# A change to a kernel

A Trainium2 kernel in raw Bass. Each change is traced through the code before it is run; then its result is given, and at the end why.

## The inputs

From the reference program:

~~~python
D_MODEL = 1024
BATCH = 1
SEQ = 1024
DEPTH = 1
DEC_BATCH = 8
DEC_SEQ = 16
PAST_LEN = 1024
CHUNK = 64
D_RNN = 1024
N_LRU_BLOCKS = 16
LRU_BLOCK = D_RNN // N_LRU_BLOCKS
CONV_W = 4
LRU_C = 8.0
SB_HEADS = 4
SB_HEAD_DIM = 128
SB_WIDTH = SB_HEADS * SB_HEAD_DIM
Q_BLOCK = 128
KEY_BLOCK = 128
ML_HEADS = 4
ML_QK_DIM = 64
ML_V_DIM = 128
ML_QK_WIDTH = ML_HEADS * ML_QK_DIM
ML_V_WIDTH = ML_HEADS * ML_V_DIM
N_BRANCH = 3
N_EXPERTS = 32
TOP_K = 4
D_FF = 512
SWIGLU_LIMIT = 7.0
SWIGLU_ALPHA = 1.702
MAX_GROUP_BLOCK = 1024
D_PLE = 256
DN_ALPHA = (2 * DEPTH) ** 0.25
DN_BETA = (8 * DEPTH) ** -0.25
LN_EPS = 1e-5
IN_WIDTHS = (D_RNN, D_RNN, SB_WIDTH, SB_WIDTH, SB_WIDTH, ML_QK_WIDTH, ML_QK_WIDTH,
             ML_V_WIDTH, ML_V_WIDTH, ML_HEADS, ML_HEADS, N_BRANCH * D_MODEL)
N_IN = sum(IN_WIDTHS)
F_GATE_OFF = sum(IN_WIDTHS[:10])
F32 = jnp.float32
kernel_name = 'hybrid_streaming_encoder_step'
~~~

The reference program's inputs, by name, type and shape:

~~~text
x_prompt: float32 [1, 1024, 1024]
x_sample: float32 [8, 16, 1024]
cache_sb_k: float32 [1, 8, 1024, 4, 128]
cache_sb_v: float32 [1, 8, 1024, 4, 128]
state_conv: float32 [1, 8, 3, 1024]
state_lru: float32 [1, 8, 1024]
state_mlstm_c: float32 [1, 8, 4, 64, 128]
state_mlstm_n: float32 [1, 8, 4, 64]
state_mlstm_m: float32 [1, 8, 4]
p_prompt: float32 [1, 1, 1024, 256]
p_sample: float32 [1, 8, 16, 256]
w_in: float32 [1, 1024, 8200]
b_in: float32 [1, 8200]
conv_w: float32 [1, 4, 1024]
conv_b: float32 [1, 1024]
lru_wr: float32 [1, 16, 64, 64]
lru_br: float32 [1, 1024]
lru_wi: float32 [1, 16, 64, 64]
lru_bi: float32 [1, 1024]
lru_lambda: float32 [1, 1024]
ml_norm_g: float32 [1, 512]
w_pa: float32 [1, 1024, 1024]
w_pb: float32 [1, 512, 1024]
w_pc: float32 [1, 512, 1024]
w_out: float32 [1, 1024, 1024]
ln1_g: float32 [1, 1024]
ln1_b: float32 [1, 1024]
router_w: float32 [1, 1024, 32]
router_b: float32 [1, 32]
exp_w1: float32 [1, 32, 1024, 1024]
exp_b1: float32 [1, 32, 1024]
exp_w2: float32 [1, 32, 512, 1024]
exp_b2: float32 [1, 32, 1024]
ple_w: float32 [1, 256, 1024]
ple_gate_w: float32 [1, 1024, 1024]
ple_gate_b: float32 [1, 1024]
ln2_g: float32 [1, 1024]
ln2_b: float32 [1, 1024]
~~~

## The kernel

This version passes the check below. Parts that the changes do not touch are left out, as marked.

~~~python
from contextlib import ExitStack, contextmanager
import numpy as np
import concourse.bass as bass
from concourse import mybir
F32 = mybir.dt.float32
I32 = mybir.dt.int32
U32 = mybir.dt.uint32
F32R = mybir.dt.float32r
ALU = mybir.AluOpType
ACT = mybir.ActivationFunctionType
AX_X = mybir.AxisListType.X
P = 128
D = 1024
DT = D // P
# ... lines 15 to 17 left out
T = TP + TS
NT = T // P
# ... lines 20 to 28 left out
NE, TOPK, FF = 32, 4, 512
FT = FF // P
PLE = 256
# ... lines 32 to 39 left out
SLOTS = 192
NSLOT = T * TOPK + NE * SLOTS
MAXBLK = NSLOT // SLOTS
PIECES = DT + PLE // P
# ... lines 44 to 46 left out
def stage_semaphores(nc):
    owned = []
    def sem(name):
        owned.append(nc.alloc_semaphore(name))
        return owned[-1]
    yield sem
    nc.clear_and_free_semaphores(owned)
    nc.all_engine_barrier()
def bank_pairs(nc, ctx):
    return [ctx.enter_context(nc.psum_tensor(f"banks{2 * i}_{2 * i + 1}", [P, 2, 512], F32)) for i in range(4)]
class WeightStream:
    RAW, WR = 6, 10
    OFFS = (O_MO, O_MQ, O_MV, O_SK, O_SV, O_SQ)
    def __init__(self, nc, ctx, g):
        self.nc = nc
        self.source = g.w_in[0].rearrange("(k p) n -> p k n", p=P)
        raw = ctx.enter_context(nc.sbuf_tensor("w_stream", [P, self.RAW * 512], F32, side="right"))
        hi = ctx.enter_context(nc.sbuf_tensor("w_stream_high", [P, self.WR * 512], F32R, side="right"))
        lo = ctx.enter_context(nc.sbuf_tensor("w_stream_low", [P, self.WR * 512], F32R, side="right"))
        self.raw, self.hi, self.lo = (t[:].rearrange("p (s n) -> p s n", n=512) for t in (raw, hi, lo))
        self.a_raw, self.a_hi, self.a_lo = (t[:, 0:3 * DT * P].rearrange("p (s k c) -> p s k c", s=3, k=DT)
                                            for t in (raw, hi, lo))
        sem = ctx.enter_context(stage_semaphores(nc))
        self.a_in = [sem(f"a_w_in{i}") for i in range(3)]
        self.a_high = sem("a_w_high")
        self.a_split = sem("a_w_split")
        self.a_done = sem("a_proj_done")
        self.v_in = [sem(f"v_w_in{i}") for i in range(self.RAW)]
        self.v_high = sem("v_w_high")
        self.v_split = sem("v_w_split")
        self.v_free = sem("v_w_free")
        self.m_prod = sem("m_prod")
        self.b_prod = sem("b_prod")
# ... lines 80 to 118 left out
def stage_front(nc, g, x_hi, x_lo, stream):
    with ExitStack() as ctx:
        sem = ctx.enter_context(stage_semaphores(nc))
        x = ctx.enter_context(nc.sbuf_tensor("x_tokens", [P, NT, D], F32))
        rows = ctx.enter_context(nc.sbuf_tensor("vector_rows", [P, P], F32))
# ... lines 124 to 131 left out
        turned = sem("x_turned")
# ... lines 133 to 135 left out
        units = [(i, q) for i in range(NT) for q in range(2)]
# ... lines 137 to 241 left out
def stage_lru(nc, g, x_hi, x_lo, stream):
    order = [("x", 0)] + [piece for m in range(DT) for piece in (("x", m + 1), ("g", m)) if piece[1] < DT]
    at = {piece: n for n, piece in enumerate(order)}
    with ExitStack() as ctx:
        sem = ctx.enter_context(stage_semaphores(nc))
        def sb(name, shape, dt=F32):
            return ctx.enter_context(nc.sbuf_tensor(name, shape, dt))
# ... lines 249 to 392 left out
        def _(act):
# ... lines 394 to 406 left out
            def gate_tanh(m):
                for c, (lo, hi) in enumerate(CHUNKS3):
# ... lines 409 to 413 left out
                    for half in range(2):
                        rows, src = slice(64 * half, 64 * half + 64), slice(64 - 64 * half, 128 - 64 * half)
# ... lines 416 to 555 left out
def stage_ml_project(nc, g, x_hi, x_lo, turn, m, stream):
    NBK, R = 6, 3
# ... lines 558 to 560 left out
    with ExitStack() as ctx:
        sem = ctx.enter_context(stage_semaphores(nc))
        def sb(name, shape, dt=F32):
            return ctx.enter_context(nc.sbuf_tensor(name, shape, dt))
# ... lines 565 to 603 left out
        turned = sem("g_turned")
# ... lines 605 to 907 left out
        sem = ctx.enter_context(stage_semaphores(nc))
        def sb(name, shape, dt=F32):
            return ctx.enter_context(nc.sbuf_tensor(name, shape, dt))
# ... lines 911 to 1033 left out
class CacheRing:
    KR, VR = 4, 4
    def __init__(self, nc, ctx, g):
        self.close = ctx.close
        self.units = [(p, half, par) for p in range(NB // 2) for half in (1, 0) for par in range(2)]
        self.kv = [t[0].rearrange("b (j p) h d -> b p j (h d)", p=P) for t in (g.cache_k, g.cache_v)]
        self.kc = ctx.enter_context(nc.sbuf_tensor("cached_k", [P, self.KR, KB // 2, 512], F32, side="right"))
        self.vc = ctx.enter_context(nc.sbuf_tensor("cached_v", [P, self.VR, KB // 2, 512], F32, side="right"))
        sem = ctx.enter_context(stage_semaphores(nc))
        self.k_in = [sem(f"s_k_in{i}") for i in range(self.KR)]
        self.v_in = [sem(f"s_v_in{i}") for i in range(self.VR)]
# ... lines 1045 to 1057 left out
    units = [(h, qb) for h in range(H) for qb in (4, 3, 5, 2, 6, 1, 7, 0)]
    N, LAG, R, WR = len(units), 3, 4, 4
# ... lines 1060 to 1062 left out
        sem = ctx.enter_context(stage_semaphores(nc))
        def sb(name, shape):
            return ctx.enter_context(nc.sbuf_tensor(name, shape, F32))
# ... lines 1066 to 1176 left out
def stage_sb_sample(nc, g, qT, k_new, v_new, cache):
    G, HALF = NB // 2, KB // 2
    phases = [(p, half) for p in range(G) for half in (1, 0)]
    units = cache.units
    F, U, KR, VR = len(phases), len(units), cache.KR, cache.VR
    HW = HALF * P
    with ExitStack() as ctx:
        sem = ctx.enter_context(stage_semaphores(nc))
        def sb(name, shape):
            return ctx.enter_context(nc.sbuf_tensor(name, shape, F32))
# ... lines 1187 to 1464 left out
def stage_mlstm(nc, g, m, ycT, load_ahead):
    U, S_IN, E_M, G_W = range(4)
    A = HD + 1
    with ExitStack() as ctx:
        sem = ctx.enter_context(stage_semaphores(nc))
        def sb(name, shape):
            return ctx.enter_context(nc.sbuf_tensor(name, shape, F32))
# ... lines 1472 to 1827 left out
class MixInputs:
    def __init__(self, nc, ctx, sem, g):
        def sb(name, shape):
            return ctx.enter_context(nc.sbuf_tensor(name, shape, F32))
        self.g = g
        self.xa = sb("xT_then_yaT_chunk", [P, DT, CHUNK3])
        self.wg, self.wp = sb("w_gates", [P, 2, DT, P]), sb("w_proj", [P, 2, DT, P])
        self.x_in = [sem("x_x_in0"), sem("x_x_in1")]
        self.wg_in = [sem(f"x_wg_in{i}") for i in range(2)]
        self.wp_in = [sem(f"x_wp_in{i}") for i in range(2)]
        self.src = ((g.w_pa, DT, 0), (g.w_pb, H, 0), (g.w_pc, H, H))
# ... lines 1839 to 1858 left out
class OutInputs:
    WR = 3
    def __init__(self, nc, ctx, sem, g):
        self.w = ctx.enter_context(nc.sbuf_tensor("w_out_piece", [P, self.WR, 512], F32, side="right"))
        self.w_in = [sem(f"o_w_in{i}") for i in range(self.WR)]
        self.source = g.w_out[0].rearrange("(k p) n -> p k n", p=P)
# ... lines 1865 to 1868 left out
def stage_mix(nc, g, mixT, yb, yc, early, out_early):
    ORDER = [(r, m) for r in (1, 2, 0) for m in range(DT)]
    C, U = len(CHUNKS3), len(ORDER)
    units = [(c, r, m) for c in range(C) for r, m in ORDER]
    NSET, RING = 4, 3
    with ExitStack() as ctx:
        sem = ctx.enter_context(stage_semaphores(nc))
        def sb(name, shape, dt=F32):
            return ctx.enter_context(nc.sbuf_tensor(name, shape, dt))
# ... lines 1878 to 1888 left out
        x_high = sem("x_x_high")
        x_split = sem("x_x_split")
# ... lines 1891 to 1902 left out
        SRC = early.src
        Y_PARTS = {0: (0, yb, 0), 1: (H, yc, 0), DT: (0, xa, 0), 2 * DT: (H, xa, H)}
# ... lines 1905 to 1924 left out
        def _(pe):
            for n, (c, r, m) in enumerate(units):
# ... lines 1927 to 1938 left out
                _, kn, first = SRC[r]
# ... lines 1940 to 1949 left out
        def _(act):
# ... lines 1951 to 1957 left out
            def y_high_part(n):
                c = n // U
                to, src, first = Y_PARTS[n % U]
# ... lines 1961 to 1993 left out
        def _(dve):
# ... lines 1995 to 1999 left out
            def y_low_part(n):
                c = n // U
                to, src, first = Y_PARTS[n % U]
# ... lines 2003 to 2020 left out
            for n, (c, r, m) in enumerate(units):
# ... lines 2022 to 2030 left out
                first = n % U < DT
# ... lines 2032 to 2042 left out
def stage_out(nc, g, mixT, x1T, early, load_ahead):
    R, WR = 3, OutInputs.WR
    w, w_in = early.w, early.w_in
    pieces = [(half, k) for half in range(2) for k in range(DT)]
    with ExitStack() as ctx:
        sem = ctx.enter_context(stage_semaphores(nc))
        def sb(name, shape, dt=F32):
            return ctx.enter_context(nc.sbuf_tensor(name, shape, dt))
# ... lines 2051 to 2060 left out
        w_split = sem("o_w_split")
# ... lines 2062 to 2077 left out
        turned = sem("o_turned")
# ... lines 2079 to 2083 left out
        def _(sp):
# ... lines 2085 to 2088 left out
            for i in range(NT):
# ... lines 2090 to 2092 left out
                src = xp[i] if i < NT - 1 else g.x_sample.rearrange("b t d -> (b t) d")
                sp.dma_start(x[:, i % R, :], src).then_inc(x_in[i % R], 16)
                if i == 0:
                    for a, v in enumerate((g.ln1_g, g.ln1_b)):
                        sp.dma_start(norm[:, a, :], v.broadcast_to([P, D])).then_inc(norm_in, 16)
# ... lines 2098 to 2100 left out
        def _(pe):
            def turn(i):
# ... lines 2103 to 2106 left out
                for half in range(2):
# ... lines 2108 to 2113 left out
                    last.then_inc(turned, 1)
            for i in range(NT + 2):
                if i < NT:
                    pe.wait_ge(m_split, i + 1)
                    for half in range(2):
# ... lines 2119 to 2122 left out
                        for k in range(DT):
                            if i == 0:
                                pe.wait_ge(w_split, half * DT + k + 1)
# ... lines 2126 to 2133 left out
        def _(dve):
            def mix_low_part(i):
                dve.wait_ge(m_high, i + 1)
                nc.vector.tensor_tensor(m_lo[:, i % 2], mixT[:, :, i * P:(i + 1) * P], m_hi[:, i % 2].bitcast(F32),
                                        ALU.subtract).then_inc(m_split, 1)
            def w_low_part(n):
# ... lines 2140 to 2142 left out
                nc.vector.tensor_tensor(w_lo[:, k, cols], w[:, n % WR, :], w_hi[:, k, cols].bitcast(F32),
                                        ALU.subtract).then_inc(w_split, 1)
# ... lines 2145 to 2176 left out
        def _(act):
            def move(i):
                for half in range(2):
                    n = 2 * i + half
                    act.wait_ge(turned, n + 1)
                    nc.scalar.copy(x1T[:, 4 * half:4 * half + 4, i * P:(i + 1) * P],
                                   g.bank[4 + n % 4][:].rearrange("p (k t) -> p k t", k=4)).then_inc(moved, 1)
            def mix_high_part(i):
                if i >= 2:
                    act.wait_ge(prod, 2 * i - 2)
                nc.scalar.copy(m_hi[:, i % 2], mixT[:, :, i * P:(i + 1) * P]).then_inc(m_high, 1)
            mix_high_part(0)
            for n, (half, k) in enumerate(pieces):
                act.wait_ge(w_in[n % WR], 16 * (n // WR + 1))
                nc.scalar.copy(w_hi[:, k, half * 512:(half + 1) * 512], w[:, n % WR, :]).then_inc(w_high, 1)
            mix_high_part(1)
            for i in range(NT + 1):
# ... lines 2194 to 2203 left out
                if i >= 1:
                    act.dma_start(g.x1_d[(i - 1) * P:i * P, :], x[:, (i - 1) % R, :]).then_inc(x1_out[(i - 1) % R], 16)
# ... lines 2206 to 2209 left out
            act.dma_start(g.x1_d[T:T + 1, :], zero[:]).then_inc(zero_out, 16)
# ... lines 2211 to 2214 left out
        def _(pool):
            pool.memset(zero[:], 0.0).then_inc(zero_ready, 1)
            pool.wait_ge(norm_in, 32)
            for i in range(NT - 1):
                pool.wait_ge(hat_ready, i + 1)
# ... lines 2220 to 2225 stand in the diff
            return ctx.enter_context(nc.sbuf_tensor(name, shape, F32))
        self.g = g
        self.rw, self.rb = sb("router_w_sb", [P, DT, NE]), sb("router_bias", [P, NE])
        self.wr, self.p_tok = sb("ple_w_piece", [P, PIECES, 512]), sb("p_tokens", [P, 3, PLE])
        self.rw_in = sem("t_rw_in")
        self.w_in = [sem(f"t_w_in{i}") for i in range(PIECES)]
        self.p_in = [sem(f"t_p_in{i}") for i in range(3)]
    def load_piece(self, sp, n):
        half, k = n // PIECES, n % PIECES
# ... lines 2235 to 2238 left out
        rows = self.g.p_prompt[0, 0, i * P:(i + 1) * P, :] if i < NT - 1 else self.g.p_sample[0].rearrange(
            "b t d -> (b t) d")
# ... lines 2241 to 2248 left out
def stage_route(nc, g, x1T, early):
    R = 3
    rw, rb, wr, p_tok, rw_in, w_in, p_in = (early.rw, early.rb, early.wr, early.p_tok, early.rw_in, early.w_in,
                                            early.p_in)
    with ExitStack() as ctx:
        sem = ctx.enter_context(stage_semaphores(nc))
        def sb(name, shape, dt=F32):
            return ctx.enter_context(nc.sbuf_tensor(name, shape, dt))
# ... lines 2257 to 2272 left out
        before = sb("picked_before_tile", [P, NT + 1, NE])
# ... lines 2274 to 2288 left out
        x1 = sb("x1_rows", [P, R, 512])
# ... lines 2290 to 2296 left out
        table_f = spare[:, 2 * SLOTS:4 * SLOTS].rearrange("b (a s) -> b a s", a=2)
        SLOT_ROWS = ((0, P), (P, SLOTS - P))
# ... lines 2299 to 2303 left out
        table_cast = sem("t_table_cast")
        table_turned = sem("t_table_turned")
# ... lines 2306 to 2308 left out
        w_split = sem("t_w_split")
        w_free = sem("t_w_free")
        x_high = sem("t_x_high")
        x_split = sem("t_x_split")
# ... lines 2313 to 2342 left out
        prod = sem("t_prod")
        biased = sem("t_biased")
# ... lines 2345 to 2353 stand in the diff
                i, half = units[n]
                if n >= R:
                    sp.wait_ge(res_out[n % R], 16 * (n // R))
                sp.dma_start(x1[:, n % R, :], g.x1_d[i * P:(i + 1) * P, half * 512:(half + 1) * 512]
                             ).then_inc(x1_in[n % R], 16)
            for a in range(3):
                sp.dma_start(b2_raw[a * NE:(a + 1) * NE, :], g.exp_b2[0]).then_inc(b2_in, 16)
            sp.dma_start(bg[:], g.ple_gate_b.broadcast_to([P, D])).then_inc(bg_in, 16)
# ... lines 2362 to 2364 left out
            for n in range(R):
                load_rows(n)
# ... lines 2367 to 2369 left out
            for n in range(PIECES, 2 * PIECES):
                sp.wait_ge(w_split, n - PIECES + 1)
                early.load_piece(sp, n)
# ... lines 2373 to 2383 stand in the diff
            pool.wait_ge(b2_clear, 1)
            pool.memset(b2_p[:].bitcast(F32), 0.0).then_inc(b2_clear, 1)
# ... lines 2386 to 2391 left out
            pool.iota(bid[:], pattern=[[1, MAXBLK]], base=0, channel_multiplier=0,
# ... lines 2393 to 2398 left out
            pool.memset(g.table[:], T).then_inc(table_clear, 1)
            pool.wait_ge(fill_out, 16)
# ... lines 2401 to 2407 stand in the diff
                    pool.indirect_dma_start(
# ... lines 2409 to 2414 stand in the diff
                pe.wait_ge(gate_m_split, 1)
                for i in range(NT):
                    if i == NT - 1:
                        pe.wait_ge(gate_T_ready, 1)
                    last = nc.tensor.transpose(g.bank[6 + i // 4 % 2][0:3 * NE, i % 4 * P:(i % 4 + 1) * P],
                                               gate_p[:, i, :], g.ident[:])
# ... lines 2421 to 2455 left out
            for n, (i, half) in enumerate(units):
                pe.wait_ge(x_split, n + 1)
# ... lines 2458 to 2460 left out
                for k in range(PIECES):
                    if i == 0:
                        pe.wait_ge(w_split, half * PIECES + k + 1)
                    if k < DT:
                        out, hi, lo, first, final = gate, x_hi[:, n % 2, k, :], x_lo[:, n % 2, k, :], k == 0, k == DT - 1
                    else:
# ... lines 2467 to 2469 left out
                        out, first, final = proj, k == DT, k == PIECES - 1
# ... lines 2471 to 2473 left out
                    if n == NT - 1 and k < PIECES - 1:
                        last.then_inc(w_free, 1)
                last.then_inc(prod, 1)
                if n == 1:
# ... lines 2478 to 2482 left out
                                     start=True, stop=True).then_inc(rank_prod, 1)
                    turn_gates()
# ... lines 2485 to 2495 stand in the diff
                i, half = units[n]
                if n >= 2:
                    act.wait_ge(prod, n - 1)
                nc.scalar.copy(x_hi[:, n % 2], x1T[:, :, i * P:(i + 1) * P]).then_inc(x_high, 1)
            def weight_high(n):
                act.wait_ge(w_in[n % PIECES], 16 * (n // PIECES + 1))
                if n >= PIECES:
                    if n < 2 * PIECES - 1:
                        act.wait_ge(w_free, n - PIECES + 1)
                    else:
                        act.wait_ge(prod, NT)
                nc.scalar.copy(w_hi[:, n % PIECES, :], wr[:, n % PIECES, :]).then_inc(w_high, 1)
# ... lines 2508 to 2511 left out
            for c, (lo, hi) in enumerate(CHUNKS3):
                act.wait_ge(logit_sum, c + 1)
                nc.scalar.copy(lgT[:, lo:hi], g.bank[3 + c][0:NE, 0:CHUNK3]).then_inc(logit_moved, 1)
# ... lines 2515 to 2523 left out
            nc.scalar.copy(b2_hi[:], b2_raw[:]).then_inc(b2_high, 1)
            act.wait_ge(b2_clear, 2)
            nc.scalar.copy(b2_p[0:2 * NE, :], b2_raw[0:2 * NE, :]).then_inc(b2_split, 1)
# ... lines 2527 to 2535 left out
            for n, (i, half) in enumerate(units):
# ... lines 2537 to 2541 left out
                if n == NT - 2:
                    for m in range(PIECES, 2 * PIECES):
                        weight_high(m)
                act.wait_ge(res_ready, n + 1)
                act.dma_start(g.residual_d[i * P:(i + 1) * P, cols], x1[:, n % R, :]).then_inc(res_out[n % R], 16)
                if n == 0:
                    for half in range(2):
                        cols = slice(half * 512, (half + 1) * 512)
                        act.dma_start(g.residual_d[T:T + P, cols], pT_hi[:, half, 0:512].bitcast(F32)
                                      ).then_inc(pad_out, 16)
# ... lines 2552 to 2559 stand in the diff
            def link(ins):
                count[0] += 1
                ins.then_inc(step, 1)
                dve.wait_ge(step, count[0])
            def rows_low(n):
                i, half = units[n]
                dve.wait_ge(x_high, n + 1)
                nc.vector.tensor_tensor(x_lo[:, n % 2], x1T[:, :, i * P:(i + 1) * P], x_hi[:, n % 2].bitcast(F32),
                                        ALU.subtract).then_inc(x_split, 1)
            def weight_low(n):
                dve.wait_ge(w_high, n + 1)
                nc.vector.tensor_tensor(w_lo[:, n % PIECES, :], wr[:, n % PIECES, :],
                                        w_hi[:, n % PIECES, :].bitcast(F32), ALU.subtract).then_inc(w_split, 1)
# ... lines 2573 to 2593 left out
            def pick():
# ... lines 2595 to 2604 left out
                nc.vector.tensor_tensor(g.gates[:].rearrange("p (i k) -> p i k", k=TOPK), top[:, :, 0:TOPK],
                                        top[:, :, 0:1].broadcast_to([P, NT, TOPK]),
                                        ALU.subtract).then_inc(diff_ready, 1)
# ... lines 2608 to 2627 left out
                nc.vector.tensor_tensor(b2_p[2 * NE:3 * NE, :], b2_raw[2 * NE:3 * NE, :],
                                        b2_hi[2 * NE:3 * NE, :].bitcast(F32), ALU.subtract).then_inc(b2_split, 1)
# ... lines 2630 to 2658 left out
            def set_control():
                link(nc.vector.tensor_tensor(cmp[:], upto.unsqueeze(1).broadcast_to([P, MAXBLK, NE]),
                                             bid[:].unsqueeze(2).broadcast_to([P, MAXBLK, NE]), ALU.is_le))
                link(nc.vector.tensor_reduce(ctl_f[:, 1:], cmp[:], AX_X, ALU.add))
                link(nc.vector.tensor_scalar(ctl_f[:, 1:], ctl_f[:, 1:], float(NE - 1), None, ALU.min))
                link(nc.vector.tensor_scalar(bid[:, 0::2], bid[:, 0::2], upto[:, NE - 1:NE], None, ALU.is_lt))
# ... lines 2665 to 2670 stand in the diff
                nc.vector.tensor_copy(g.b1T[:, :, 0:FT], turned[:, :, 0:FT]).then_inc(b1_moved, 1)
                nc.vector.tensor_scalar(g.b1T[:, :, FT:], turned[:, :, FT:], 1.0, None, ALU.add).then_inc(b1_moved, 1)
            def cast_table():
                dve.wait_ge(table_in, 16)
                words = table_rows.rearrange("b (s a) -> b a s", a=2)
                nc.vector.tensor_copy(table_f[:, 0, :], words[:, 0, :].bitcast(I32))
                nc.vector.tensor_copy(table_f[:, 1, :], words[:, 1, :]).then_inc(table_cast, 1)
            def keep_table():
                dve.wait_ge(table_clear, 3)
                dve.wait_ge(table_turned, 4)
                for r, (lo, rows) in enumerate(SLOT_ROWS):
                    tokens = g.bank[0][0:rows, r * 64:r * 64 + MAXBLK]
                    if r:
                        nc.vector.tensor_scalar(g.table[rows:2 * rows, :, r], tokens, 2.0, 1.0, ALU.mult, ALU.add)
                        nc.vector.tensor_scalar(g.table[0:rows, :, r], tokens, 2.0, None, ALU.mult
                                                ).then_inc(tokens_moved, 1)
                    else:
                        nc.vector.tensor_copy(g.table[0:rows, :, r], tokens).then_inc(tokens_moved, 1)
                    nc.vector.tensor_scalar(unused[0:rows, :], tokens, T - 0.5, None, ALU.is_gt).then_inc(unused_ready, 1)
                    dve.wait_ge(unused_ready, r + 1)
                    dve.wait_ge(tokens_moved, 2 * r + 1)
                    nc.vector.scalar_tensor_tensor(out=g.table[0:rows, :, 2 + r], in0=unused[0:rows, :],
# ... lines 2693 to 2698 stand in the diff
            rows_low(0)
            for n in range(PIECES):
                weight_low(n)
            rows_low(1)
            for c in range(5):
# ... lines 2704 to 2706 left out
                nc.vector.tensor_tensor(pT_lo[:, :, part],
                                        g.bank[6 + c % 2][:].rearrange("p (k t) -> p k t", k=2)[:, :, 0:n * P],
                                        pT_hi[:, :, part].bitcast(F32), ALU.subtract).then_inc(p_moved, 1)
            move_b1()
            pick()
            for n in range(len(units)):
# ... lines 2713 to 2716 left out
                if n == NT - 2:
                    for m in range(PIECES, 2 * PIECES):
                        weight_low(m)
                if n == 3:
                    count_blocks()
                if n == 4:
# ... lines 2723 to 2731 stand in the diff
    HF = FF // 2
    HALF_D = DT // 2
    K_ORDER = [k for q in range(HALF_D) for k in (q, q + HALF_D)]
    GLU_LIMIT = float(np.float32(7.0 / (1.0 + np.exp(-1.702 * 7.0))))
    OUTS = ((6, 1, 0), (7, 1, 1), (4, 0, 0), (5, 0, 1))
    with ExitStack() as ctx:
# ... lines 2738 to 2744 stand in the diff
        w1_hi = sb("expert_w1_high", [P, 2, DT, 2, HF], F32R)
        w2_hi = sb("expert_w2_high", [P, FT, D], F32R)
        b1T, table, gate_table = g.b1T, g.table, g.gate_table
# ... lines 2748 to 2755 stand in the diff
        low = sb("low_part_and_bias", [P, 2, 2, SLOTS])
        act_t = sb("expert_act", [P, 2, SLOTS])
        act_p = sb("expert_act_parts", [P, FT, 2 * SLOTS], F32R)
        act_hi, act_r1 = act_p[:, :, 0:SLOTS], act_p[:, :, S0:S0 + 2 * S1]
# ... lines 2760 to 2770 stand in the diff
        t_high = sem("e_t_high")
        t_moved = sem("e_t_moved")
        w1_high = sem("e_w1_high")
        w1_split = sem("e_w1_split")
# ... lines 2775 to 2786 left out
        y_ready = sem("e_y_ready")
        y_free = sem("e_y_free")
        y_left = sem("e_y_left")
        y_low = sem("e_y_low")
# ... lines 2791 to 2803 left out
        def w1_chunk(tile, f):
            return tile[:, f // 2, :, :, f % 2 * P:(f % 2 + 1) * P]
        @block.sync
        def _(sp):
            def load_w1(e, pair):
                src = g.exp_w1[0][bass.ds(e, 1)].rearrange("o (k p) n -> p (o k) n", p=P)
                for part in range(2):
                    lo = part * FF + pair * HF
                    sp.dma_start(w1[:, pair, :, part, :], src[:, :, lo:lo + HF]).then_inc(w1_in[pair], 16)
            def load_w2(e):
# ... lines 2814 to 2827 stand in the diff
            sp.wait_ge(w1_split, 2)
            load_w1(e, 0)
            sp.wait_ge(w1_all_split, 1)
            load_w1(e, 1)
            def step(n, par, ahead):
# ... lines 2833 to 2836 left out
                if ahead == 2:
                    e2 = expert_of(sp, n + 2)
                    sp.wait_ge(w1_split, 3 * n + 5)
# ... lines 2840 to 2844 left out
        def _(pool):
            def wait(semaphore, value):
                pool.wait_ge(semaphore, value)
                pool.nop().then_inc(waits_passed, 1)
            def gather(n):
                pool.tensor_copy(idx[:], table[:, bass.ds(n, 1), 0:2].rearrange("p o r -> p (o r)")
                                 ).then_inc(idx_ready, 1)
                wait(idx_ready, n + 1)
                pool.indirect_dma_start(
                    out=xg[:], out_offset=None, in_=g.x1_d,
                    in_offset=bass.IndirectOffsetOnAxis(ap=idx[:, 0:1], axis=0)).then_inc(xg_in, 16)
                pool.indirect_dma_start(
                    out=xg_rest[:], out_offset=None, in_=g.x1_d.rearrange("t (a d) -> (t a) d", a=2),
                    in_offset=bass.IndirectOffsetOnAxis(ap=idx[:, 1:2], axis=0)).then_inc(xg_in, 16)
            def keep_codes(n):
                pool.tensor_copy(out_idx[:], table[:, bass.ds(n, 1), 2:4].rearrange("p o r -> p (o r)")
                                 ).then_inc(codes_kept, 1)
                wait(codes_kept, n + 1)
            def w1_last_low_part(m):
                wait(w1_high, 4 * m + FT)
                pool.tensor_tensor(w1_chunk(w1_lo, FT - 1), w1_chunk(w1, FT - 1),
                                   w1_chunk(w1_hi, FT - 1).bitcast(F32), ALU.subtract).then_inc(w1_last_split, 1)
# ... lines 2867 to 2877 stand in the diff
                    if ahead == 2:
                        gather(n + 2)
# ... lines 2880 to 2882 left out
                for r, (lo, rows) in enumerate(ROWS):
                    pool.indirect_dma_start(
                        out=g.residual_d, out_offset=bass.IndirectOffsetOnAxis(ap=out_idx[0:rows, r:r + 1], axis=0),
                        in_=y[0:rows, r, :], in_offset=None, compute_op=ALU.add).then_inc(y_out, 16)
                wait(y_out, 32 * n + 32)
                pool.nop().then_inc(y_left, 1)
# ... lines 2889 to 2907 stand in the diff
                    if f < FT - 1:
                        pe.wait_ge(w1_split, 3 * n + f + 1)
# ... lines 2910 to 2945 left out
                            last.then_inc(y_ready, 1)
            each_block(pe, step)
# ... lines 2948 to 2957 stand in the diff
                nc.scalar.copy(xgT[:, par, q::HALF_D, 0, :],
                               g.bank[q % 2][:, 0:2 * SLOTS].rearrange("p (k s) -> p k s", k=2)).then_inc(t_high, 1)
# ... lines 2960 to 2964 left out
            def step(n, par, ahead):
                n4 = 4 * n
                for f in range(FT):
# ... lines 2968 to 2978 left out
                    nc.scalar.copy(w2_hi[:, f, :], w2[:, f, :]).then_inc(w2_high, 1)
                    act.wait_ge(act_ready, n4 + f + 1)
                    nc.scalar.copy(act_hi[:, f, :], act_t[:, f % 2, :]).then_inc(act_high, 1)
# ... lines 2982 to 2987 left out
                act.wait_ge(y_left, n + 1)
# ... lines 2989 to 2998 left out
                    w1_high_part(FT - 1, n + 1)
            each_block(act, step)
# ... lines 3001 to 3006 stand in the diff
            def rows_low_part(par, m, q):
                dve.wait_ge(t_high, 4 * m + q + 1)
                hi, lo = (xgT[:, par, q::HALF_D, a, :] for a in range(2))
                nc.vector.tensor_tensor(lo, g.bank[q % 2][:, 0:2 * SLOTS].rearrange("p (k s) -> p k s", k=2),
                                        hi.bitcast(F32), ALU.subtract).then_inc(t_moved, 1)
# ... lines 3012 to 3016 left out
            def step(n, par, ahead):
# ... lines 3018 to 3025 left out
                for f in range(FT):
# ... lines 3027 to 3040 left out
                    nc.vector.tensor_tensor(w2_lo[:, f, :], w2[:, f, :],
                                            w2_hi[:, f, :].bitcast(F32), ALU.subtract).then_inc(w2_split, 1)
# ... lines 3043 to 3060 left out
def stage_combine(nc, g):
    with ExitStack() as ctx:
        sem = ctx.enter_context(stage_semaphores(nc))
        def sb(name, shape):
            return ctx.enter_context(nc.sbuf_tensor(name, shape, F32))
# ... lines 3066 to 3080 left out
        y_out = sem("k_y_out")
        block = ctx.enter_context(nc.Block())
        @block.sync
        def _(sp):
            for i in range(NT):
                sp.dma_start(res[:, i, :], g.residual_d[i * P:(i + 1) * P, :]).then_inc(res_in[i], 16)
                if i == 0:
                    for a, v in enumerate((g.ln2_g, g.ln2_b)):
                        sp.dma_start(norm[:, a, :], v.broadcast_to([P, D])).then_inc(norm_in, 16)
            yp = g.o_y_p[0].rearrange("(i p) d -> i p d", p=P)
            for i in range(NT):
                sp.wait_ge(y_ready, i + 1)
                dst = yp[i] if i < NT - 1 else g.o_y_s.rearrange("b t d -> (b t) d")
                sp.dma_start(dst, res[:, i, :]).then_inc(y_out, 16)
            sp.wait_ge(y_out, 16 * NT)
# ... lines 3096 to 3133 left out
def build_program(nc, i, o):
# ... lines 3135 to 3143 left out
    g.x1_d = nc.dram_tensor("x1_scratch", (T + 1, D), F32).ap()
# ... lines 3145 to 3151 left out
    g.table_d = nc.dram_tensor("slot_table_scratch", (NSLOT, 2), I32).ap()
    with ExitStack() as ctx:
        def sb(name, shape, dt=F32):
            return ctx.enter_context(nc.sbuf_tensor(name, shape, dt))
        g.pair = bank_pairs(nc, ctx)
        g.bank = [g.pair[i // 2][:, i % 2, :] for i in range(8)]
        g.ident, g.eps = sb("ident", [P, P]), sb("ln_eps", [P, 1])
        g.gates = sb("expert_gates", [P, NT * TOPK])
        g.ctl = sb("loop_control", [P, 1 + MAXBLK], I32)
# ... lines 3161 to 3166 stand in the diff
            g.ones, g.neg_ones, g.tri_neg, g.tri_before = (
                tb(n, [P, P]) for n in ("ones", "neg_ones", "tri_neg", "tri_before"))
            g.strict, g.strict_s, g.causal, g.causal_s = (
# ... lines 3170 to 3177 left out
            with ExitStack() as early:
                m = Shared()
                with ExitStack() as attend:
                    with ExitStack() as split:
                        x_hi = split.enter_context(nc.sbuf_tensor("xT_high", [P, DT, T], F32R, side="right"))
                        x_lo = split.enter_context(nc.sbuf_tensor("xT_low", [P, DT, T], F32R, side="right"))
# ... lines 3184 to 3203 left out
                ycT = late.enter_context(nc.sbuf_tensor("ycT", [P, H, T], F32))
                sem = early.enter_context(stage_semaphores(nc))
                mix_early = MixInputs(nc, late, sem, g)
                with ExitStack() as recur:
                    def rb(name, shape):
                        return recur.enter_context(nc.sbuf_tensor(name, shape, F32))
# ... lines 3210 to 3222 stand in the diff
        stage_combine(nc, g)
def kernel(**inputs):
    import concourse.bacc as bacc
    from concourse.bass_utils import run_bass_kernel_spmd
    names = ("x_prompt", "x_sample", "cache_sb_k", "cache_sb_v", "state_conv", "state_lru", "state_mlstm_c",
             "state_mlstm_n", "state_mlstm_m", "p_prompt", "p_sample", "w_in", "b_in", "conv_w", "conv_b",
             "lru_wr", "lru_br", "lru_wi", "lru_bi", "lru_lambda", "ml_norm_g", "w_pa", "w_pb", "w_pc", "w_out",
             "ln1_g", "ln1_b", "router_w", "router_b", "exp_w1", "exp_b1", "exp_w2", "exp_b2", "ple_w",
             "ple_gate_w", "ple_gate_b", "ln2_g", "ln2_b")
    shapes = ((1, TP, D), (NB, LS, D), (1, 1, TP, H, HD), (1, 1, TP, H, HD), (1, 1, CW - 1, D), (1, 1, D),
# ... lines 3233 to 3242 left out
~~~

## The check

Each version is built for the chip and then run in the instruction-level simulator with its race detector on. The run must end, and the outputs must be finite and agree with the reference within bounds. A version can fail by a data race, a semaphore race, a deadlock, NaN or inf, wrong values, a read of memory that it has not written, or a refusal by the build. The simulator fills memory that was never written with NaN and refuses most reads of bytes that still belong to an earlier tile. The race detector takes semaphore waits and drains, with what follows from them, as order. Queue order serves between TensorE's matmuls and transposes, except in the row-tile case below; on another engine it does not order a compute instruction's write after an earlier compute instruction's read, whatever the distance. It also counts as data races, when nothing orders them, two engines on one PSUM bank and 32-partition quadrant, reads included; two matmuls from different row tiles of one tiling mode into one bank and quadrant; and two Pool instructions in which different Q7 cores both read or both write the same 16 partitions, the cores being counted from each operand's start partition. A wait on an engine's compute instruction covers its earlier compute instructions. Most reads of SBUF or PSUM bytes last written under another tensor's name are refused, padding included.

## Change 1, to the kernel above

~~~diff
--- before.py
+++ after.py
@@ -2220,6 +2220,15 @@
                 pool.tensor_tensor(x[:, i % R, :], x[:, i % R, :], norm[:, 0, :], ALU.mult).then_inc(scaled, 1)
                 pool.wait_ge(scaled, i + 1)
                 pool.tensor_tensor(x[:, i % R, :], x[:, i % R, :], norm[:, 1, :], ALU.add).then_inc(x1_ready, 1)
+class FirstBlock:
+    def __init__(self, sem, g):
+        rows = g.rows[:]
+        self.w1 = rows[:, 0:8 * D].rearrange("p (c k a n) -> p c k a n", c=2, k=DT, a=2)
+        self.xg, self.xg_rest = rows[:, 8 * D:9 * D], rows[:, 4 * D:4 * D + D // 2]
+        self.xg_in = sem("e_xg_in")
+        self.idx_ready = sem("e_idx_ready")
+        self.w1_in = [sem(f"e_w1_first_in{f}") for f in range(2)]
+        self.res_out = [sem(f"t_res_out{i}") for i in range(3)]
 class RouteInputs:
     def __init__(self, nc, ctx, sem, g):
         def sb(name, shape):
@@ -2345,9 +2354,12 @@
         sig_ready = sem("t_sig_ready")
         mul_ready = sem("t_mul_ready")
         res_ready = sem("t_res_ready")
-        res_out = [sem(f"t_res_out{i}") for i in range(R)]
+        res_out = g.first.res_out
+        ctl_ready = sem("t_ctl_ready")
+        tables_kept = sem("t_tables_kept")
         block = ctx.enter_context(nc.Block())
         units = [(i, half) for half in range(2) for i in range(NT)]
+        TABLE_AT = 13
         @block.sync
         def _(sp):
             def load_rows(n):
@@ -2373,11 +2385,23 @@
             for i in range(3, NT):
                 sp.wait_ge(p_turned, (i - 3) // 2 + 1)
                 early.load_p(sp, i)
-            for n in range(R, len(units)):
+            for n in range(R, TABLE_AT + 2):
                 load_rows(n)
             sp.wait_ge(scattered, 16 * NT * TOPK)
             sp.dma_start(table_rows.bitcast(I32), g.table_d.rearrange("(b s) o -> b (s o)", s=SLOTS)
                          ).then_inc(table_in, 16)
+            for n in range(TABLE_AT + 2, len(units)):
+                load_rows(n)
+            sp.wait_ge(ctl_ready, 1)
+            sp.wait_ge(x_split, len(units))
+            sp.wait_ge(x_high, len(units))
+            e = sp.value_load(g.ctl[0:1, 1:2], min_val=0, max_val=NE - 1)
+            src = g.exp_w1[0][bass.ds(e, 1)].rearrange("o (k p) n -> p (o k) n", p=P)
+            for f, landed in enumerate(g.first.w1_in):
+                for part in range(2):
+                    lo = part * FF + f * P
+                    sp.dma_start(g.first.w1[:, 0, :, part, f * P:(f + 1) * P], src[:, :, lo:lo + P]
+                                 ).then_inc(landed, 16)
         @block.gpsimd
         def _(pool):
             pool.memset(gate_T[:].bitcast(F32), 0.0).then_inc(b2_clear, 1)
@@ -2401,7 +2425,6 @@
             pool.wait_ge(ids_ready, 2)
             pool.wait_ge(dest_ready, 1)
             pool.wait_ge(gates_kept, 1)
-            pool.wait_ge(w_split, 2 * PIECES)
             for i in range(NT):
                 for k in range(TOPK):
                     c = i * TOPK + k
@@ -2409,6 +2432,17 @@
                         out=g.table_d, out_offset=bass.IndirectOffsetOnAxis(ap=dest[:, c:c + 1], axis=0),
                         in_=code[:, i, k, :], in_offset=None).then_inc(scattered, 16)
             pool.wait_ge(scattered, 16 * NT * TOPK)
+            pool.wait_ge(tables_kept, 1)
+            pool.tensor_copy(g.idx[:], g.table[:, 0, 0:2]).then_inc(g.first.idx_ready, 1)
+            pool.wait_ge(g.first.idx_ready, 1)
+            pool.wait_ge(x_split, len(units))
+            pool.wait_ge(x_high, len(units))
+            pool.indirect_dma_start(
+                out=g.first.xg, out_offset=None, in_=g.x1_d,
+                in_offset=bass.IndirectOffsetOnAxis(ap=g.idx[:, 0:1], axis=0)).then_inc(g.first.xg_in, 16)
+            pool.indirect_dma_start(
+                out=g.first.xg_rest, out_offset=None, in_=g.x1_d.rearrange("t (a d) -> (t a) d", a=2),
+                in_offset=bass.IndirectOffsetOnAxis(ap=g.idx[:, 1:2], axis=0)).then_inc(g.first.xg_in, 16)
         @block.tensor
         def _(pe):
             def turn_gates():
@@ -2485,11 +2519,13 @@
                     bias_rows(0)
                 if n:
                     bias_rows(n)
-            pe.wait_ge(table_cast, 1)
-            for a in range(2):
-                for r, (lo, rows) in enumerate(SLOT_ROWS):
-                    nc.tensor.transpose(g.bank[a][0:rows, r * 64:r * 64 + MAXBLK], table_f[:, a, lo:lo + rows],
-                                        g.ident[0:MAXBLK, 0:MAXBLK]).then_inc(table_turned, 1)
+                if n == TABLE_AT + 1:
+                    pe.wait_ge(table_cast, 1)
+                    for a in range(2):
+                        for r, (lo, rows) in enumerate(SLOT_ROWS):
+                            nc.tensor.transpose(g.bank[a][0:rows, r * 64:r * 64 + MAXBLK],
+                                                table_f[:, a, lo:lo + rows], g.ident[0:MAXBLK, 0:MAXBLK]
+                                                ).then_inc(table_turned, 1)
         @block.scalar
         def _(act):
             def rows_high(n):
@@ -2552,8 +2588,6 @@
                         act.dma_start(g.residual_d[T + P:T + SLOTS, cols],
                                       pT_hi[0:SLOTS - P, half, 0:512].bitcast(F32)).then_inc(pad_out, 16)
             act.wait_ge(pad_out, 64)
-            for s in res_out:
-                act.wait_ge(s, 16 * (2 * NT // R))
         @block.vector
         def _(dve):
             count = [0]
@@ -2665,6 +2699,7 @@
                 link(nc.vector.tensor_reduce(ctl_f[:, 0:1], bid[:, 0::2], AX_X, ALU.add))
                 link(nc.vector.tensor_scalar(ctl_f[:, 0:1], ctl_f[:, 0:1], 1.0, None, ALU.subtract))
                 link(nc.vector.tensor_copy(g.ctl[:], ctl_f[:]))
+                dve.nop().then_inc(ctl_ready, 1)
             def move_b1():
                 dve.wait_ge(b1_turned, 1)
                 turned = g.bank[1][:, 0:2 * P].rearrange("p (e f) -> p e f", e=NE)
@@ -2693,6 +2728,8 @@
                                                    scalar=place_of[0:rows, r:r + 1], in1=tokens, op0=ALU.mult,
                                                    op1=ALU.add).then_inc(tokens_moved, 1)
                     dve.wait_ge(tokens_moved, 2 * r + 2)
+                    if r:
+                        dve.nop().then_inc(tables_kept, 1)
                 nc.vector.tensor_copy(g.gate_table[:, :, 0], g.bank[1][:, 0:MAXBLK])
                 for lo in (0, SLOTS - P):
                     nc.vector.tensor_copy(g.gate_table[lo:lo + SLOTS - P, :, 1], g.bank[1][0:SLOTS - P, 64:64 + MAXBLK])
@@ -2723,9 +2760,10 @@
                     place()
                 if n == 5:
                     set_control()
-                if n == 2 * NT - 2:
+                if n == TABLE_AT:
                     cast_table()
-            keep_table()
+                if n == TABLE_AT + 1:
+                    keep_table()
 def stage_experts(nc, g):
     S0, S1 = P, SLOTS - P
     ROWS = ((0, S0), (S0, S1))
@@ -2738,7 +2776,7 @@
         sem = ctx.enter_context(stage_semaphores(nc))
         def sb(name, shape, dt=F32):
             return ctx.enter_context(nc.sbuf_tensor(name, shape, dt))
-        w1 = sb("expert_w1", [P, 2, DT, 2, HF])
+        w1, xg = g.first.w1, g.first.xg
         w2 = sb("expert_w2", [P, FT, D])
         w1_lo = sb("expert_w1_low", [P, 2, DT, 2, HF], F32R)
         w2_lo = sb("expert_w2_low", [P, FT, D], F32R)
@@ -2748,8 +2786,7 @@
         b1 = sb("expert_b1", [P, 2, DT])
         gate = sb("slot_gates", [P, 2, 2])
         out_idx = sb("slot_rows_out", [P, 2], I32)
-        idx = sb("slot_tokens", [P, 2], I32)
-        xg = sb("slot_rows", [P, D])
+        idx = g.idx
         xg_rest = sb("slot_rows_rest", [P, D // 2])
         xgT = sb("slot_rowsT", [P, 2, DT, 2, SLOTS], F32R)
         hid = sb("gate_and_up", [P, 2, 2, SLOTS])
@@ -2760,11 +2797,11 @@
         act_lo = (act_p[:, :, SLOTS + S1:], act_p[:, :, SLOTS:SLOTS + S1])
         y = sb("expert_y", [P, 2, D])
         gate_picked = sem("e_gate_picked")
-        idx_ready = sem("e_idx_ready")
+        idx_ready, xg_in = g.first.idx_ready, g.first.xg_in
         codes_kept = sem("e_codes_kept")
         b1_picked = sem("e_b1_picked")
-        xg_in, y_out = (sem(f"e_{n}") for n in ("xg_in", "y_out"))
-        w1_first_in = sem("e_w1_first_in")
+        y_out = sem("e_y_out")
+        w1_first_high = sem("e_w1_first_high")
         w1_in = [sem(f"e_w1_in{pair}") for pair in range(2)]
         w2_in = sem("e_w2_in")
         t_ready = sem("e_t_ready")
@@ -2814,14 +2851,7 @@
                 sp.dma_start(w2[:], g.exp_w2[0][bass.ds(e, 1)].rearrange("o (k p) n -> p (o k) n", p=P)
                              ).then_inc(w2_in, 16)
             e = expert_of(sp, 0)
-            src = g.exp_w1[0][bass.ds(e, 1)].rearrange("o (k p) n -> p (o k) n", p=P)
-            for f, landed in enumerate((w1_first_in, w1_in[0])):
-                if f:
-                    sp.wait_ge(w1_first_in, 32)
-                for part in range(2):
-                    lo = part * FF + f * P
-                    sp.dma_start(w1[:, 0, :, part, f * P:(f + 1) * P], src[:, :, lo:lo + P]).then_inc(landed, 16)
-            sp.wait_ge(xg_in, 32)
+            sp.wait_ge(t_ready, 4)
             load_w1(e, 1)
             load_w2(e)
             e = expert_of(sp, 1)
@@ -2867,11 +2897,12 @@
                 wait(w1_last_split, m + 1)
                 wait(w1_split, 3 * m + 3)
                 pool.nop().then_inc(w1_all_split, 1)
-            gather(0)
-            pool.nop().then_inc(y_left, 1)
             pool.wait_ge(t_ready, 4)
             gather(1)
             w1_last_low_part(0)
+            for s in g.first.res_out:
+                pool.wait_ge(s, 16 * (2 * NT // 3))
+            pool.nop().then_inc(y_left, 1)
             def step(n, par, ahead):
                 if ahead:
                     wait(t_ready, 4 * n + 8)
@@ -2889,19 +2920,19 @@
             each_block(pool, step)
         @block.tensor
         def _(pe):
-            def turn_rows(m, q):
+            def turn_rows(m, q, rest=xg_rest):
                 pe.wait_ge(xg_in, 32 * m + 32)
                 pe.wait_ge(t_moved, 4 * m + q + 1)
                 turned = g.bank[q % 2][:, 0:2 * SLOTS].rearrange("p (k s) -> p k s", k=2)
                 for k in range(2):
                     f = q + k * HALF_D
                     nc.tensor.transpose(turned[:, k, 0:S0], xg[:, f * P:(f + 1) * P], g.ident[:])
-                nc.tensor.transpose(turned[:, :, S0:SLOTS], xg_rest[:, q * P:(q + 1) * P], g.ident[:]
+                nc.tensor.transpose(turned[:, :, S0:SLOTS], rest[:, q * P:(q + 1) * P], g.ident[:]
                                     ).then_inc(t_ready, 1)
             for s, credits in ((t_moved, 2), (h_free, 2), (y_free, 4)):
                 nc.tensor.nop().then_inc(s, credits)
             for q in range(4):
-                turn_rows(0, q)
+                turn_rows(0, q, g.first.xg_rest)
             def step(n, par, ahead):
                 n4 = 4 * n
                 for f in range(FT):
@@ -2948,10 +2979,17 @@
         @block.scalar
         def _(act):
             def w1_high_part(f, m):
+                if f < 2 and isinstance(m, int):
+                    act.wait_ge(g.first.w1_in[f], 32)
+                elif f < 2:
+                    act.wait_ge(w1_in[0], 32 * m)
+                else:
+                    act.wait_ge(w1_in[1], 32 * m + 32)
                 if f == 0 and isinstance(m, int):
-                    act.wait_ge(w1_first_in, 32)
-                else:
-                    act.wait_ge(w1_in[f // 2], 32 * m + 32)
+                    nc.scalar.copy(w1_chunk(w1_hi, 0)[:, :, 0, :], w1_chunk(w1, 0)[:, :, 0, :]
+                                   ).then_inc(w1_first_high, 1)
+                    nc.scalar.copy(w1_chunk(w1_hi, 0)[:, :, 1, :], w1_chunk(w1, 0)[:, :, 1, :]).then_inc(w1_high, 1)
+                    return
                 nc.scalar.copy(w1_chunk(w1_hi, f), w1_chunk(w1, f)).then_inc(w1_high, 1)
             def rows_high_part(par, m, q):
                 act.wait_ge(t_ready, 4 * m + q + 1)
@@ -3001,6 +3039,15 @@
         @block.vector
         def _(dve):
             def w1_low_part(f, m4):
+                if f == 0 and isinstance(m4, int):
+                    dve.wait_ge(w1_first_high, 1)
+                    nc.vector.tensor_tensor(w1_chunk(w1_lo, 0)[:, :, 0, :], w1_chunk(w1, 0)[:, :, 0, :],
+                                            w1_chunk(w1_hi, 0)[:, :, 0, :].bitcast(F32), ALU.subtract)
+                    dve.wait_ge(w1_high, 1)
+                    nc.vector.tensor_tensor(w1_chunk(w1_lo, 0)[:, :, 1, :], w1_chunk(w1, 0)[:, :, 1, :],
+                                            w1_chunk(w1_hi, 0)[:, :, 1, :].bitcast(F32), ALU.subtract
+                                            ).then_inc(w1_split, 1)
+                    return
                 dve.wait_ge(w1_high, m4 + f + 1)
                 nc.vector.tensor_tensor(w1_chunk(w1_lo, f), w1_chunk(w1, f), w1_chunk(w1_hi, f).bitcast(F32),
                                         ALU.subtract).then_inc(w1_split, 1)
@@ -3161,6 +3208,7 @@
         g.table = sb("slot_table", [P, MAXBLK, 4], I32)
         g.gate_table = sb("slot_gate_table", [P, MAXBLK, 2])
         g.b1T = sb("expert_b1T", [P, NE, D // P])
+        g.idx = sb("slot_tokens", [P, 2], I32)
         with ExitStack() as trunk:
             def tb(name, shape):
                 return trunk.enter_context(nc.sbuf_tensor(name, shape, F32))
@@ -3210,13 +3258,15 @@
                     m.qz, m.kT, m.k_tok = ycT, rb("ml_kT", [P, 2, T]), rb("ml_k", [P, NT, 256])
                     m.v_aug, m.o_gate = rb("ml_v", [P, NT, H, HD + 1]), rb("ml_o", [P, NT, 512])
                     stage_mlstm(nc, g, m, ycT, mix_early.load_ahead)
-                xT = early.enter_context(nc.sbuf_tensor("xT", [P, DT, T], F32, side="right"))
+                g.rows = ctx.enter_context(nc.sbuf_tensor("xT_then_expert_w1", [P, DT * T], F32, side="right"))
+                xT = g.rows[:].rearrange("p (k t) -> p k t", k=DT)
                 with ExitStack() as pieces:
                     out_early = OutInputs(nc, pieces, sem, g)
                     stage_mix(nc, g, xT, qT, ycT, mix_early, out_early)
                     late.close()
                     sem = early.enter_context(stage_semaphores(nc))
                     route = RouteInputs(nc, early, sem, g)
+                    g.first = FirstBlock(ctx.enter_context(stage_semaphores(nc)), g)
                     stage_out(nc, g, xT, xT, out_early, route.load_ahead)
                 stage_route(nc, g, xT, route)
         stage_experts(nc, g)
~~~

### Trace

1. Hunks in order.
 - `FirstBlock`: views on `g.rows` (`w1`, `xg`, `xg_rest`), plus semaphores `xg_in`, `idx_ready`, `w1_in[2]`, `res_out[3]`.
 - Route: shared `res_out`, new `ctl_ready`, `tables_kept`, `TABLE_AT = 13`.
 - SP: the table load moves between row loads 14 and 15, and the first W1 chunks are loaded at the end.
 - Pool: the wait `w_split, 2 * PIECES` goes, and block 0's gather is added.
 - PE: table transposes (banks 0, 1) move to n = 14.
 - ACT: the final `res_out` waits go.
 - DVE: two nops are added; cast at 13, keep at 14.
 - Experts: `w1`, `xg`, `idx` become shared. The prologues of SP, Pool, PE, ACT and DVE change.
 - Build: `g.idx` is added, and xT becomes `g.rows`, owned by `ctx`.

2. Sizes of the views. Tokens number 1152, so NT = 9 and DT * T = 9216 = 9 * D words. `w1` takes 0:8192, c = 0 being 8*2*256 = 4096 words and c = 1 being 4096:8192. `xg` is 8192:9216. `xg_rest` is 4096:4608, inside c = 1. The early W1 DMAs name only `[:, 0, ...]`, so they miss both gather targets. `load_w1(e, 1)` overwrites `xg_rest`, but comes after `sp.wait_ge(t_ready, 4)`, which the fourth transpose of block 0 raises. All views belong to one tensor, so no other name's bytes are read.

3. Do the early DMAs overwrite x1T while it is read? The printed readers are `rows_high` (raises `x_high`) and `rows_low` (raises `x_split`), 18 units each. SP and Pool both wait for 18 on both. Earlier PE reads, if the router has them, precede unit products, and `rows_high(17)` waits `prod` 16, so they have completed. Closed by those waits.

4. Control value. The last `link` waits on `step` after the copy to `g.ctl`, then `dve.nop().then_inc(ctl_ready, 1)`. A nop alone is no completion signal, but here the DVE's wait on the copy's own semaphore stands before it. SP's `value_load` waits `ctl_ready`.

5. `tables_kept`. For r = 0 `tokens_moved` reaches 2; for r = 1 it reaches 3 and then 4. The nop follows `wait_ge(tokens_moved, 4)`. The un-semaphored write of `g.table[rows:2 * rows, :, r]` precedes later awaited DVE instructions, so it is covered. Pool copies `g.table[:, 0, 0:2]` to `g.idx`, [128, 2] to [128, 2], and waits `idx_ready` before the indirect DMAs. Row T for unused slots is the zero row written in `stage_out`; 2T lies inside the halved view of T + 1 rows.

6. Does the moved table create a cycle? DVE at 13 waits `table_in`. SP before that has issued rows up to 14, where `load_rows(14)` waits `res_out[2]` at 16*4, the output of unit 11, already produced. SP then waits for the scatters, whose Pool conditions arise by about unit 4. PE at the end of unit 14 waits `table_cast`; unit 14 needs `x_split` 15. DVE at 14 waits `table_turned` 4; its rows come from `load_rows(14)`. If DVE does `rows_low(16)` first, ACT needs `prod` 15, which PE raises before the transposes. No cycle on the printed lines.

7. Removed `w_split` 20 wait. Could `table_rows` lie in a buffer still used by the weight pieces? The definition of `spare` is left out. Unit 11's output requires `res_ready` 12, and DVE runs `weight_low` for the second half at n = 7, so SP's `load_rows(14)` already implies `w_split` 20. A weight-piece or p_tok alias is closed by that.

8. Banks 0 and 1 at n = 14. Previously the transposes followed the late cast; now units 15 to 17 run around them. The bank choice of `gate` and `proj` is on left-out lines. Printed uses are logits in 3 to 5, turning in 6 and 7, b1 in bank 1 early. If the units rotated through 0 or 1, `keep_table` reads would meet PE writes. The printed lines do not show that they do.

9. Removed `res_out` waits. The last outputs read `x1_rows` after `stage_route` frees it, and expert tiles may cover those bytes. Pool now waits all three at 16*6 = 96 (six outputs per slot, matching 18 units) before `pool.nop().then_inc(y_left, 1)`. ACT waits `y_left` before its later writes, and the accumulate into `residual_d` follows too, since Pool itself waited. A tile other than y over `x1_rows` would race, unless its writes too come after those waits. Roughly: large expert tiles w2, w1_lo, w2_lo, w1_hi, w2_hi are 112 KiB, rests and xgT 26, hid, low, act about 13.5, so y sits near 155 KiB. `x1_rows` comes late in route's list, after some 119 KiB on top of about 40. An overlap with y is plausible, but the exact address cannot be formed.

10. Expert semaphores. `idx_ready` is 1 from route and gather(1) brings 2, as `wait(idx_ready, n + 1)` wants. `xg_in` is 32, and gather(1) starts only after `t_ready` 4, so PE's reads of both first buffers are over. `w1_in[0]` of the expert stage now starts at 0; for m = 1 the first `load_w1(e, 0)` gives 32 = `32 * m`. `w1_in[1]` stays `32 * m + 32`. `w1_high` rises once for chunk 0, after both halves; DVE reads half 0 after `w1_first_high`, half 1 after `w1_high` 1, and raises `w1_split` once. Loop values of m are not ints, otherwise the earlier code's `isinstance` test would have skipped the waits for their loads.

11. Does moving the first `y_left` block Pool? It waits for `t_ready` 4, `w1_high` 4, `w1_split` 3 and route's outputs, none depending on y. `waits_passed` loses one increment; no printed line waits on it.

12. Lifetimes. Early's semaphore clear does not touch `g.first`'s, which belong to `ctx`, so in-flight W1 loads may cross the stage. `g.rows` lies on the right side, below `OutInputs`, which closes first. Space: w1 plus xg were 9216 words in experts, exactly `g.rows`; idx is merely moved.

13. Weighing: the riskiest access is the early write of `g.rows` over x1T, closed by the `x_split` and `x_high` waits for 18. What remains open is `x1_rows` against expert tiles and the bank choice, both on unseen lines; either would show as a data race. A pass is the likelier forecast.

Verdict before the run: it passes the check (chance of passing: 72 in 100).

### Result

The version passed the check. It also gave the right result on a Trainium2 chip.

## Why change 1 passed

A near version failed with a data race:

~~~text
RaceCondition: Single-core race (core 0)
WRITE(expert_y) without proper synchronization with prior op READ(x1_rows) that updates t_res_out0 to 96, but this WRITE only waited on t_res_out0 >= 80 since its last clear or decrement (50 increments before that are not counted). The prior op is SDMA packets on HWDGE queue of Activation (qActDynamicHW) engines 0,1,2,3,4,5,6,7,8,9,10,11,12,13,14,15 (#29 on engine 0).
[cut]
~~~

From that version to this one:

~~~diff
--- before.py
+++ after.py
@@ -2898,5 +2898,4 @@
                 wait(w1_split, 3 * m + 3)
                 pool.nop().then_inc(w1_all_split, 1)
-            pool.nop().then_inc(y_left, 1)
             pool.wait_ge(t_ready, 4)
             gather(1)
@@ -2904,4 +2903,5 @@
             for s in g.first.res_out:
                 pool.wait_ge(s, 16 * (2 * NT // 3))
+            pool.nop().then_inc(y_left, 1)
             def step(n, par, ahead):
                 if ahead:
~~~

The change drops ACT's closing waits on `res_out`, so the last residual outputs, which read `x1_rows`, may still be in flight when the expert stage reuses those bytes. The near version's message shows that `expert_y` lies over them. Its write had waited only for `t_res_out0` at 80, while the output's read completes at 96.

Each of the three slots serves six of the 18 units, so its last output brings the semaphore to 96. `load_rows` waits at most for `16 * (n // R)`, which is 80, so the route stage alone never waits for the last output.

In the near version `pool.nop().then_inc(y_left, 1)` stood before the Pool's waits on `g.first.res_out`. ACT's `act.wait_ge(y_left, n + 1)` could therefore be met while the outputs were still reading.

Here the nop follows `pool.wait_ge(s, 16 * (2 * NT // 3))` for all three semaphores, so the first `y_left` carries the full 96 of each. A nop is no completion signal for engine work, but here it only passes on waits that the Pool has already met. The writes of `y` themselves are on left-out lines.

The deciding rule comes from the check and from the Trainium skill's DMA page: a wait for less than a DMA's full completion count does not order a later access after that DMA.

The trace in hindsight. Step 9 decided it: it found the dropped waits, recounted 96 from six outputs per slot, and named the nop placed after them as the gate for `y`. 

Step 13 gave the riskiest place to `g.rows` over x1T and left `x1_rows` open. The near run shows that `expert_y` over `x1_rows` was the place that broke.

Step 8 rested on left-out bank choices, step 9 on a rough address, and step 6 on a guess that the scatter conditions arise "by about unit 4". The pass settles for the simulator that no other expert tile raced with the last outputs, that no bank conflict arose at unit 14, and that the moved table load made no deadlock.

To carry over. When a stage's final waits on outgoing DMAs are moved into the next stage, check that the full count of every such semaphore is awaited before the signal that frees whichever tile may reuse the source bytes, not merely somewhere in the same prologue.
